# A change to a kernel

A Trainium2 kernel in Tile. Each change is traced through the code before it is run; then its result is given, and at the end why.

## The inputs

From the reference program:

~~~python
D_MODEL = 2048
BATCH = 1
SEQ = 256
DEPTH = 2
GRID_W = 64
CTX_LEN = 256
HEAD_DIM = 128
NA_HEADS = 8
NA_WIDTH = NA_HEADS * HEAD_DIM
NA_KH_MAX = 8
NA_KW = 16
S5_WIDTH = 1024
S5_GROUP = 16
S5_GROUPS = S5_WIDTH // S5_GROUP
S5_STATE = 64
DT_MIN = 1e-3
DT_MAX = 1e-1
GQA_HEADS = 16
GQA_KV_HEADS = 4
GQA_WIDTH = GQA_HEADS * HEAD_DIM
GQA_KV_WIDTH = GQA_KV_HEADS * HEAD_DIM
ROPE_THETA = 10000.0
Q_BLOCK = 128
EVEN_IN = 4 * NA_WIDTH + 2 * S5_WIDTH
EVEN_OUT = NA_WIDTH + S5_WIDTH
ODD_IN = 2 * GQA_WIDTH + 2 * GQA_KV_WIDTH
DN_ALPHA = (2 * DEPTH) ** 0.25
DN_BETA = (8 * DEPTH) ** -0.25
LN_EPS = 1e-6
RMS_EPS = 1e-6
kernel_name = "hybrid_natten_s5_gqa_flow_backbone"
~~~

The reference program's inputs, by name, type and shape:

~~~text
x: float32 [1, 256, 2048]
c: float32 [1, 2048]
ctx: float32 [1, 256, 2048]
c_ctx: float32 [2048]
ada_w: float32 [2, 2048, 6144]
ada_b: float32 [2, 6144]
ln_g: float32 [2, 2048]
ln_b: float32 [2, 2048]
ev_w_in: float32 [1, 2048, 6144]
ev_w_out: float32 [1, 2048, 2048]
na_rpb: float32 [1, 8, 15, 31]
s5_a_re: float32 [1, 2, 64, 64]
s5_a_im: float32 [1, 2, 64, 64]
s5_log_dt: float32 [1, 2, 64]
s5_b_re: float32 [1, 2, 64, 64, 16]
s5_b_im: float32 [1, 2, 64, 64, 16]
s5_c_re: float32 [1, 2, 64, 16, 64]
s5_c_im: float32 [1, 2, 64, 16, 64]
s5_d: float32 [1, 1024]
s5_glu_w: float32 [1, 1024, 1024]
s5_glu_b: float32 [1, 1024]
od_w_in: float32 [1, 2048, 5120]
od_w_out: float32 [1, 2048, 2048]
q_norm_g: float32 [1, 128]
k_norm_g: float32 [1, 128]
~~~

## The kernel

This version passes the check below. Parts that the changes do not touch are left out, as marked.

~~~python
import math
from contextlib import ExitStack
import numpy as np
import concourse.bass as bass
import concourse.tile as tile
from concourse import mybir
from concourse._compat import with_exitstack
from concourse.masks import make_identity
import concourse._compat as _compat
def _warn_once_fixed(msg, *args, **kwargs):
    kwargs.pop("level", None)
    pass
_compat.warn_once_per_call_stack = _warn_once_fixed
_compat.log.warn_once_per_call_stack = _warn_once_fixed
try:
    import concourse.bass as _b
    _b.log.warn_once_per_call_stack = _warn_once_fixed
except Exception:
# ... lines 19 to 25 left out
P = 128
D = 2048
T = 256
NT = 512
KT = D // P
HD = 128
SCALE = HD ** -0.5
ALPHA = 4.0 ** 0.25
EV_IN = 6144
OD_IN = 5120
NAH = 8
G = 64
GH = 32
Q = 8
NC_ = NT // Q
LN_EPS = 1e-6
# ... lines 42 to 51 stand in the diff
    bigp = ctx.enter_context(tc.tile_pool(name="bigp", bufs=1))
    mm = ctx.enter_context(tc.tile_pool(name="mm", bufs=2, space=bass.MemoryType.PSUM))
    bb = ctx.enter_context(tc.tile_pool(name="bb", bufs=6, space=bass.MemoryType.PSUM))
    dr = ctx.enter_context(tc.tile_pool(name="dr", bufs=1, space=bass.MemoryType.DRAM))
    ctx.enter_context(tc.manual_schedule())
    def bank():
        return bb.tile([P, 512], F32, name="b")
    def mbank():
        return mm.tile([P, 512], F32, name="m")
    def act(o, i, f=AF.Copy, **kw):
        return S.activation(o, i, f, **kw)
    ident = const.tile([P, P], F32, name="ident")
    make_identity(nc, ident)
    big_h = bigp.tile([P, KT, NT], F32R, name="big_h")
    big_l = bigp.tile([P, KT, NT], F32R, name="big_l")
    tabs = const.tile([P, 320], F32, name="tabs")
    SY.dma_start(tabs, A["consts"])
# ... lines 69 to 78 left out
    for r0, n, a in ((0, 16, A["c"]), (16, 16, A["c_ctx"]), (32, 16, A["ln_g"]), (48, 16, A["ln_b"]),
                     (64, 8, A["s5_glu_b"]), (72, 1, A["q_norm_g"]), (73, 1, A["k_norm_g"])):
        SY.dma_start(vrow[r0:r0 + n], dram(a, 0, [[P, n], [1, P]]))
    pv = mbank()
    PE.transpose(pv[:, :nrow], vrow, ident[:nrow, :nrow])
    vcol = const.tile([P, nrow], F32, name="vcol")
    V.tensor_copy(vcol, pv[:, :nrow])
    cst = const.tile([P, KT, 32], F32, name="cst")
# ... lines 87 to 99 left out
    mod = [const.tile([P, 2, 2, KT], F32, name=f"mod{l}") for l in range(2)]
    class Stream:
        def __init__(self):
            self.jobs, self.raw, self.tl = [], {}, {}
            self.i = self.nl = self.ns = 0
        def add(self, w, ld, k0, nk, c0, ncol):
            self.jobs.append((w, ld, k0, nk, c0, ncol))
        def load(self):
            w, ld, k0, nk, c0, ncol = self.jobs[self.nl]
            r = wpool.tile([P, 2048], F32, name="wraw")
            SY.dma_start(r[:, :nk * ncol].rearrange("p (k n) -> p k n", k=nk),
                         dram(w, k0 * P * ld + c0, [[ld, P], [P * ld, nk], [1, ncol]]))
            self.raw[self.nl] = r
            self.nl += 1
        def split(self):
            _, _, _, nk, _, ncol = self.jobs[self.ns]
            n = nk * ncol
            r = self.raw.pop(self.ns)
# ... lines 118 to 121 left out
            self.tl[self.ns] = (h[:, :n].rearrange("p (k n) -> p k n", k=nk),
                                l[:, :n].rearrange("p (k n) -> p k n", k=nk))
            self.ns += 1
        def ahead(self, nl):
            while self.nl < min(self.i + nl, len(self.jobs)) and self.nl < self.ns + 2:
                self.load()
        def get(self):
            i = self.i
            self.ahead(2)
            while self.ns < min(i + 2, len(self.jobs)):
                if self.ns >= self.nl:
                    self.load()
                self.split()
                self.ahead(3)
            self.i += 1
            return self.tl.pop(i)
    ws = Stream()
# ... lines 139 to 154 stand in the diff
    def mm3(ps, wh, wl, xh, xl, start, stop):
# ... lines 156 to 162 stand in the diff
        for k in range(nk):
# ... lines 164 to 170 stand in the diff
        for a, ko in enumerate(korder):
            wh, wl = ws.get()
            for t in range(2):
                c = t0 + t * P
                for k in range(8):
                    kk = ko * 8 + k
                    PE.matmul(ps[:, t, :], big_h[:, kk, c:c + P], wh[:, k, :],
                              start=(a == 0 and k == 0 and t == 0), stop=False, skip_group_check=True)
                    PE.matmul(ps[:, t, :], big_h[:, kk, c:c + P], wl[:, k, :],
                              start=False, stop=False, skip_group_check=True)
                    PE.matmul(ps[:, t, :], big_l[:, kk, c:c + P], wh[:, k, :], start=False,
                              stop=(a == 1 and k == 7), skip_group_check=True)
                    if k % 4 == 3:
                        pump()
        return ps
    adw = A["ada_w"]
    adb = A["ada_b"]
    def ada_columns(l, s, ps, row, n, base):
        for q in range(n // P):
            PE.transpose(ps[:, q * P:(q + 1) * P], row[:, q * P:(q + 1) * P], ident)
    def rsqrt(y, v, n, tmp):
        yi = y.bitcast(I32)
        V.tensor_scalar(yi, v.bitcast(I32), 1, None, op0=OP.logical_shift_right)
        V.tensor_scalar(yi, yi, -1.0, float(0x5F3759DF), op0=OP.mult, op1=OP.add)
        for _ in range(4):
            V.tensor_mul(tmp, y, y)
            V.scalar_tensor_tensor(tmp, tmp, -0.5, v, op0=OP.mult, op1=OP.mult)
            V.scalar_tensor_tensor(y, tmp, 1.5, y, op0=OP.add, op1=OP.mult)
    NA_ACC = 6
    UB = 4 * 1024
    for b in range(4):
        ws.add(W_IN, EV_IN, 4 * b, 4, UB, 512)
        ws.add(W_IN, EV_IN, 4 * b, 4, UB + 512, 256)
    for m in range(NA_ACC, 8):
        ws.add(W_IN, EV_IN, 0, KT, UB + m * P, P)
    for m in range(8):
        ws.add(W_IN, EV_IN, 0, KT, 5 * 1024 + m * P, P)
# ... lines 208 to 216 stand in the diff
            for ko in (1, 0):
                ws.add(W_OUT, D, ko * 8, 8, n * 256, 256)
    for half in range(2):
        for n in range(4):
            for ko in (0, 1):
                ws.add(X_IN, OD_IN, ko * 8, 8, 2048 + n * 256, 256)
    for hp in range(8):
        for ko in (0, 1):
            ws.add(X_IN, OD_IN, ko * 8, 8, hp * 256, 256)
        for hh in range(2):
            ws.add(X_IN, OD_IN, 0, KT, 3072 + (2 * hp + hh) * P, P)
    for n in range(8):
        for ko in (0, 1):
            ws.add(X_OUT, D, ko * 8, 8, n * 256, 256)
# ... lines 231 to 236 stand in the diff
        xs, ap_, brow = {}, {}, st.tile([1, 2 * D], F32, name="brow")
        SY.dma_start(brow, dram(adb, 0, [[2 * D, 1], [1, 2 * D]]))
        def load_x(b):
            t = st.tile([P, 4, 512], F32, name="xs")
            for i, a in enumerate((A["ctx"], A["x"])):
                SY.dma_start(t[:, 2 * i:2 * i + 2, :],
                             dram(a, b * 512, [[D, P], [P * D, 2], [1, 512]]))
            xs[b] = t
        def load_ada(b, kq):
            t = st.tile([P, 4, 2, 512], F32, name="adp", bufs=3)
            for s in range(2):
                SY.dma_start(t[:, :, s, :], dram(adw, kq * 4 * P * 3 * D + s * D + b * 512,
                                                 [[3 * D, P], [P * 3 * D, 4], [1, 512]]))
            ap_[b, kq] = t
        apsum = {}
        def ada_piece(b, kq):
            if kq == 0:
                apsum[b] = mbank()
            ps, t = apsum[b], ap_.pop((b, kq))
            for k in range(4):
                for j in range(4):
                    PE.matmul(ps[32 * j:32 * j + 32, :256], cst[:, kq * 4 + k, :],
                              t[:, k, j // 2, (j % 2) * 256:(j % 2) * 256 + 256],
                              start=(kq == 0 and k == 0), stop=False, tile_position=(0, 32 * j))
            if kq == 3:
                for j in range(4):
                    c0 = (j // 2) * D + b * 512 + (j % 2) * 256
                    PE.matmul(ps[32 * j:32 * j + 32, :256], ones, brow[:, c0:c0 + 256],
                              start=False, stop=True, tile_position=(0, 32 * j))
        def ada_done(b):
            ps = apsum.pop(b)
# ... lines 268 to 270 left out
            for q in range(2):
                PE.transpose(pt[:, q * P:(q + 1) * P], row[:, q * P:(q + 1) * P], ident)
# ... lines 273 to 277 left out
        def make_h(b):
            for kk in range(4):
                kt = 4 * b + kk
                ps = mbank()
                for t in range(4):
                    PE.transpose(ps[:, t * P:(t + 1) * P], xs[b][:, t, kk * P:(kk + 1) * P], ident)
                hf = st.tile([P, NT], F32, name="hf", bufs=2)
                for v, o in ((1, 0), (0, T)):
                    act(hf[:, o:o + T], ps[:, o:o + T], AF.Identity, scale=mod[0][:, 1, v, kt:kt + 1],
                        bias=mod[0][:, 0, v, kt:kt + 1])
                V.tensor_copy(big_h[:, kt, :], hf)
                V.tensor_sub(big_l[:, kt, :], hf, big_h[:, kt, :])
        acc = [bank() for _ in range(NA_ACC)]
        def first(b, i, wh, wl):
            ct = i % 4
            for k in range(4):
                kt = 4 * b + k
                mm3(acc[i], wh[:, k, ct * P:(ct + 1) * P], wl[:, k, ct * P:(ct + 1) * P],
                    big_h[:, kt, :], big_l[:, kt, :], kt == 0, kt == KT - 1)
# ... lines 297 to 300 left out
        ws.ahead(2)
        for b in range(4):
# ... lines 303 to 308 left out
            w = ws.get()
            for i in range(NA_ACC):
                if i == 4:
                    w = ws.get()
# ... lines 313 to 321 left out
    gbp = zs.enter_context(tc.tile_pool(name="gbp", bufs=1, side="right", reuse_waits="tile"))
    gb = gbp.tile([P, 8, NT], F32, name="gb")
    uvp = ExitStack()
    uev = uvp.enter_context(tc.tile_pool(name="uev", bufs=2, side="right", reuse_waits="tile"))
    def u_out(m, ps):
        up = uev.tile([P, Q, NC_], F32, name="up")
        act(up, ps.rearrange("p (j i) -> p i j", i=Q))
        GP.dma_start(Ud[m * P:(m + 1) * P, :], up.rearrange("p i j -> p (i j)"))
    for m in range(NA_ACC):
        u_out(m, acc[m])
    for m in range(NA_ACC, 8):
        u_out(m, aform(0, NT))
    uvp.close()
    ev = ph1.enter_context(tc.tile_pool(name="ev", bufs=1, side="right", reuse_waits="tile"))
    def s5_half(hf):
        g0 = hf * GH
        with tc.tile_pool(name=f"sp{hf}", bufs=1, side="right", reuse_waits="tile") as sp:
            yield from s5_body(hf, g0, sp)
    def s5_body(hf, g0, sp):
        sub = ExitStack()
        def subpool(nm):
            sub.close()
            return sub.enter_context(tc.tile_pool(name=f"{nm}{hf}", bufs=1, side="right", reuse_waits="tile"))
        U = sp.tile([P, GH, NC_], F32, name="U")
        St = sp.tile([P, NC_ + 1, 2, GH], F32, name="St")
        pw = sp.tile([P, 10, 2, GH], F32, name="pw")
        l8 = sp.tile([P, 2, GH], F32, name="l8")
        pe_t = sp.tile([P, 10, 2, GH], F32, name="pe_t")
        pd_t = sp.tile([P, 8, 2, GH], F32, name="pd_t")
        bbar = sp.tile([P, 2, GH + 1, 16], F32, name="bbar")
        par = {nm: sp.tile([P, GH, 16], F32, name="p" + nm) for nm in ("s5_c_re", "s5_c_im")}
# ... lines 353 to 379 stand in the diff
            PE.transpose(pa[:, s * GH:(s + 1) * GH], an[:, s].rearrange("g k p -> g (k p)"), ident[:GH, :GH])
        PE.transpose(pa[:16, 64:96], dn, ident[:GH, :GH])
        am = pp.tile([P, 2, GH], F32, name="am")
        act(am.rearrange("p s g -> p (s g)"), pa[:, :64])
        V.memset(dcol, 0.0)
        V.tensor_copy(dcol[:16], pa[:16, 64:96])
        ar, ai = am[:, 0], am[:, 1]
        yield
        def params(nm, isb):
            p = bank()
            t = nat.pop(nm)
            for c in range(16):
                src = t[:, c::16] if isb else t[:, c * P:(c + 1) * P]
                PE.transpose(p[:, c * GH:(c + 1) * GH], src, ident[:GH, :GH])
            o = par[nm] if nm in par else pp.tile([P, GH, 16], F32, name="p" + nm)
            act(o, p.rearrange("p (c g) -> p g c", c=16))
            par[nm] = o
# ... lines 397 to 401 left out
        def tl(nm, k=n):
            if nm not in names:
                names[nm] = pp.tile([P, k], F32, name="d_" + nm)
            return names[nm]
# ... lines 406 to 429 left out
        def vsincos(sn, cn, x, ta, tb, h):
# ... lines 431 to 433 left out
            prev = x
            for i in range(4):
# ... lines 436 to 441 left out
                V.scalar_tensor_tensor(h, ta, -c, prev, op0=OP.mult, op1=OP.add)
                prev = h
# ... lines 444 to 459 left out
        vexp(tl("dt"), ldt, tl("t0"), tl("t1"), tl("t2"))
        yield
        V.tensor_mul(tl("x"), ar, tl("dt"))
        vexp(tl("mag"), tl("x"), tl("t0"), tl("t1"), tl("t2"))
        yield
        V.tensor_mul(tl("x"), ai, tl("dt"))
        vsincos(tl("sn"), tl("cn"), tl("x"), tl("t0"), tl("t1"), tl("t2"))
# ... lines 467 to 471 left out
        den, nr, f = tl("t0"), tl("t1"), pp.tile([P, 2, GH], F32, name="f")
# ... lines 473 to 535 left out
        def drive(bt):
            gs = slice(4 * bt, 4 * bt + 4)
# ... lines 538 to 550 left out
            for g in range(4):
                for s in range(2):
                    o = ps[g // 2].rearrange("p (g s n) -> p g s n", g=2, s=2)[:, g % 2, s]
                    PE.transpose(o, d[:, s, g].rearrange("p c i -> p (c i)"), ident)
            dT = dp.tile([P, 4, 2, P], F32, name="dT", bufs=2)
            for i in range(2):
                act(dT[:, 2 * i:2 * i + 2].rearrange("p g s n -> p (g s n)"), ps[i])
            yield
            pw_ = bank().rearrange("p (g s j) -> p g s j", g=4, s=2)
            for g in range(4):
                for s in range(2):
                    PE.matmul(pw_[:64, g, s], dT[:, g, s, :64], U[:, 4 * bt + g], start=True, stop=True)
                    PE.matmul(pw_[64:, g, s].rearrange("p (b j) -> p b j", b=2), dT[:, g, s, 64:],
# ... lines 564 to 581 stand in the diff
        for j in range(NC_):
            t1 = cp.tile([P, 2, GH], F32, name="sc1", bufs=2)
            t2 = cp.tile([P, 2, GH], F32, name="sc2", bufs=2)
            V.tensor_mul(t1, St[:, j], l8r)
# ... lines 586 to 592 stand in the diff
            tmp = cp.tile([P, 16, 2, GH], F32, name="rtmp")
            act(tmp[64:], sv[:, :16])
            act(sv[:, :16], sv[:, 31:15:-1])
            act(sv[:, 16:], tmp[64:, ::-1])
            yield
        kpl = subpool("s5k")
        V.memset(zk, 0.0)
        V.tensor_copy(zk[:16, 0], ident[:16, :16])
        yout = {}
        def outp(bt):
            gs = slice(4 * bt, 4 * bt + 4)
# ... lines 604 to 621 left out
            for g in range(4):
                PE.matmul(k0[32 * g:32 * g + 32], di[:, g], zk.rearrange("p m c -> p (m c)"),
                          start=True, stop=False, tile_position=(0, 32 * g))
            for s in range(2):
                for g in range(4):
                    c0 = (4 * bt + g) * 16
                    PE.matmul(k0[32 * g:32 * g + 32], bf[:64, s, c0:c0 + 32],
                              e[:64, s, g, 0:8].rearrange("p m c -> p (m c)"),
                              start=False, stop=s == 1, tile_position=(0, 32 * g))
                for g in range(4):
                    c0 = (4 * bt + g) * 16
                    PE.matmul(k1[32 * g:32 * g + 32], bf[64:, s, c0:c0 + 32],
                              e[64:, s, g, 2:10].rearrange("p m c -> p (m c)"),
                              start=s == 0, stop=s == 1, tile_position=(64, 32 * g))
            kp = kpl.tile([P, 240], F32, name="kp", bufs=2)
# ... lines 637 to 649 stand in the diff
                gg = 4 * bt + g
                PE.matmul(py[:, g], tt[:, g], U[:, gg], start=True, stop=False)
                for s in range(2):
                    PE.matmul(py[:, g], e[:, s, g, 1:9].rearrange("p m c -> p (m c)"), St[:, :NC_, s, gg],
# ... lines 654 to 660 stand in the diff
        sub.close()
    def s5_all():
        for hf in range(2):
            yield from s5_half(hf)
    def twosilu(o, ps):
# ... lines 666 to 678 stand in the diff
    with tc.tile_pool(name="glu", bufs=1, side="right", reuse_waits="tile") as gp:
        zf = gp.tile([P, 8, NT], F32, name="zf")
        zh = gp.tile([P, 8, NT], F32R, name="zh")
        zl = gp.tile([P, 8, NT], F32R, name="zl")
# ... lines 683 to 689 stand in the diff
            V.tensor_mul(t, t, yt)
            act(t, t, AF.Tanh, scale=CG)
            act(yt, yt, scale=0.5)
            V.scalar_tensor_tensor(zf[:, m].rearrange("p (j i) -> p i j", i=Q), t, 1.0, yt,
                                   op0=OP.add, op1=OP.mult)
            act(zh[:, m], zf[:, m])
            V.tensor_sub(zl[:, m], zf[:, m], zh[:, m])
        gbh = const.tile([P, 8], F32, name="gbh")
        V.tensor_scalar(gbh, vcol[:, 64:72], 0.5, None, op0=OP.mult)
        for m in range(8):
            ps = aform(0, NT, 8, zh, zl)
            th = gp.tile([P, NT], F32, name="gth", bufs=2)
            act(th, ps, AF.Tanh, scale=0.5, bias=gbh[:, m:m + 1])
            V.scalar_tensor_tensor(gb[:, m], th, 1.0, gb[:, m], op0=OP.add, op1=OP.mult)
            V.tensor_mul(gb[:, m], gb[:, m], zf[:, m])
    ph2 = ExitStack()
    zap = zs.enter_context(tc.tile_pool(name="zap", bufs=1, side="right", reuse_waits="tile"))
    za = zap.tile([P, NAH, NT], F32, name="za")
    ap2 = ph2.enter_context(tc.tile_pool(name="ap2", bufs=2, side="right", reuse_waits="tile"))
    att = ph2.enter_context(tc.tile_pool(name="att", bufs=1, side="right", reuse_waits="tile"))
    def ada_quad(l, s):
        bt = ap2.tile([4, 2, 256], F32, name="abias", bufs=1)
        GP.dma_start(bt, dram(adb, l * 3 * D + s * D, [[256, 4], [1024, 2], [1, 256]]))
        ps = bank()
        for k in range(KT):
            for i in range(2):
                t = ap2.tile([P, 1024], F32, name="aw")
                SY.dma_start(t, dram(adw, (l * D + k * P) * 3 * D + s * D + i * 1024, [[3 * D, P], [1, 1024]]))
                yield
                for j in range(4):
                    PE.matmul(ps[32 * j:32 * j + 32, i * 256:i * 256 + 256], cst[:, k, :], t[:, j * 256:j * 256 + 256],
                              start=(k == 0 and i == 0), stop=False, tile_position=(0, 32 * j), skip_group_check=True)
        for j in range(4):
            PE.matmul(ps[32 * j:32 * j + 32], oh4[:, j], bt.rearrange("j i n -> j (i n)"), start=False, stop=True,
                      tile_position=(0, 32 * j), skip_group_check=True)
# ... lines 725 to 727 left out
        else:
# ... lines 729 to 732 left out
            for q in range(4):
                PE.transpose(pt[:, q * P:(q + 1) * P], row[:, q * P:(q + 1) * P], ident)
            ptv = pt.rearrange("p (i q j v) -> p i q j v", i=2, q=2, j=4)
            for v in range(2):
                for i in range(2):
                    V.tensor_scalar(mod[l][:, s, v, 8 * i:8 * i + 8].rearrange("p (j q) -> p q j", j=4),
                                    ptv[:, i, :, :, v], float(s), None, op0=OP.add)
            yield
    zpad = att.tile([56, P], F32, name="zpad")
    V.memset(zpad, 0.0)
    GP.dma_start(zpad[:, 48:79], dram(A["na_rpb"], 4 * 31, [[15 * 31, NAH], [31, 7], [1, 31]]))
    GP.dma_start(Rd, bass.AP(tensor=zpad.tensor, offset=zpad.offset + 63, ap=[[P, 56], [-1, 64], [1, 64]]))
    def load_bias(h):
# ... lines 746 to 752 stand in the diff
        h = att.tile([P, 512], F32R, name=o + "h", bufs=bufs)
        l = att.tile([P, 512], F32R, name=o + "l", bufs=bufs)
        act(h[:, :n], ps)
        V.tensor_sub(l[:, :n], ps, h[:, :n])
        return h, l
    def softmax_pt(pt, n, name):
        h = att.tile([P, 512], F32R, name=name + "h", bufs=1)
        l = att.tile([P, 512], F32R, name=name + "l", bufs=1)
# ... lines 761 to 771 stand in the diff
        vh, vl = hilo("v", pv_, bufs=1)
        yield
        V.tensor_add(bias.rearrange("p t (k c) -> p t k c", k=4), bias.rearrange("p t (k c) -> p t k c", k=4),
                     negm[:, None, None, :].to_broadcast([P, 2, 4, 64]))
        pl = [bank(), bank()]
        for t in range(2):
            c = T + t * P
            mm3(pl[t], qh[:, c:c + P], ql[:, c:c + P], kh, kl, True, True)
# ... lines 780 to 785 stand in the diff
        mx = att.tile([P, 4], F32, name="mx", bufs=2)
        sm = att.tile([P, 4], F32, name="sm", bufs=2)
        for t in range(2):
            act(pr[:, t, :T], pl[t][:, :T], scale=SCALE)
            V.scalar_tensor_tensor(pr[:, t, T:], pl[t][:, T:], SCALE, bias[:, t], op0=OP.mult, op1=OP.add)
        V.tensor_reduce(mx[:, 0:2], pr, axis=AX.X, op=OP.max)
        V.tensor_reduce(mx[:, 2:4], pc, axis=AX.X, op=OP.max)
        V.tensor_scalar(mx[:, 0:2], mx[:, 0:2], -1.0, None, op0=OP.mult)
        V.tensor_scalar(mx[:, 2:4], mx[:, 2:4], -SCALE, None, op0=OP.mult)
        yield
# ... lines 796 to 806 left out
        for kk in range(2):
            p = bank()
            for k_ in range(2):
                for t in range(2):
                    PE.transpose(p[:, k_ * T + t * P:k_ * T + (t + 1) * P],
                                 pr[:, t, (2 * kk + k_) * P:(2 * kk + k_ + 1) * P], ident)
            pts.append(p)
        p = bank()
        for k_ in range(2):
            for t in range(2):
                PE.transpose(p[:, k_ * T + t * P:k_ * T + (t + 1) * P], pr2[:, t, k_ * P:(k_ + 1) * P], ident)
        pts.append(p)
# ... lines 819 to 825 left out
            s_ = sp_[k_ // 2]
            mm3(po[:, T:], vh[:, k_ * P:(k_ + 1) * P], vl[:, k_ * P:(k_ + 1) * P],
                s_[0][:, k_ % 2], s_[1][:, k_ % 2], k_ == 0, k_ == 3)
        V.tensor_mul(za[:, h], po, gl)
        yield
    def gate_bcast(l, v, dst):
        for j in range(4):
            p = bank()
            PE.matmul(p, sel[32 * j:32 * j + 32, v, :], grow[32 * j:32 * j + 32, l, :], start=True, stop=True,
                      tile_position=(32 * j, 0))
# ... lines 836 to 849 stand in the diff
        c = slice(hf * T, hf * T + T)
        for kt in range(8, 16):
            act(big_h[:, kt, c], gb[:, kt - 8, c], scale=0.25)
            V.scalar_tensor_tensor(big_l[:, kt, c], gb[:, kt - 8, c], 0.25, big_h[:, kt, c], op0=OP.mult, op1=OP.subtract)
        for kt in range(8):
            act(big_h[:, kt, c], za[:, kt, c], scale=0.5)
            V.scalar_tensor_tensor(big_l[:, kt, c], za[:, kt, c], 0.5, big_h[:, kt, c], op0=OP.mult, op1=OP.subtract)
    zs.close()
    ph3 = ExitStack()
    op = ph3.enter_context(tc.tile_pool(name="op", bufs=1, side="right", reuse_waits="tile"))
    gate = op.tile([P, 2, D], F32, name="gate0")
    for v in range(2):
        for _ in gate_bcast(0, v, gate[:, v]):
            pass
    a1 = const.tile([P, 2, KT], F32, name="a1")
    b1 = const.tile([P, 2, KT], F32, name="b1")
# ... lines 866 to 868 left out
        V.tensor_add(b1[:, v], b1[:, v], mod[1][:, 0, v])
    def norm_stats(tt_, st_, mv, n):
        for t in range(2):
            V.bn_aggr(mv[:, t], st_[:, t])
        ve = small.tile([P, 2], F32, name="ve")
        rs = small.tile([P, 2], F32, name="rs")
        tm = small.tile([P, 2], F32, name="tm")
        V.tensor_scalar(ve, mv[:, :, 1], LN_EPS, None, op0=OP.add)
        rsqrt(rs, ve, 2, tm)
        return rs
    def layer0_half(hf):
        src = (A["ctx"], A["x"])[hf]
        v = 1 - hf
        t = op.tile([P, 2, D], F32, name="t0")
        st_ = op.tile([P, 2, 8, 6], F32, name="st0", bufs=2)
        for n in range(8):
            cs = slice(n * 256, n * 256 + 256)
            xp = op.tile([P, 2, 256], F32, name="xp", bufs=2)
            GP.dma_start(xp, dram(src, n * 256, [[D, P], [P * D, 2], [1, 256]]))
            ps = bform(hf * T, (1, 0))
            V.tensor_mul(t[:, :, cs], ps, gate[:, v, None, cs].to_broadcast([P, 2, 256]))
            V.scalar_tensor_tensor(t[:, :, cs], xp, ALPHA, t[:, :, cs], op0=OP.mult, op1=OP.add)
            for i in range(2):
                V.bn_stats(st_[:, i, n], t[:, i, cs])
        return t, st_
    def norm_h1(hf, t, st_):
        v = 1 - hf
        mv = op.tile([P, 2, 2], F32, name="mv", bufs=2)
        rs = norm_stats(t, st_, mv, D)
        for i in range(2):
            V.tensor_scalar(t[:, i], t[:, i], mv[:, i, 0:1], rs[:, i:i + 1], op0=OP.subtract, op1=OP.mult)
        if hf == 1:
            GP.dma_start(Nd.rearrange("t p n -> p t n"), t)
        yield
        for k2 in range(8):
            p = bank().rearrange("p (k t n) -> p k t n", k=2, t=2)
            for k_ in range(2):
                kt = 2 * k2 + k_
                for i in range(2):
                    PE.transpose(p[:, k_, i], t[:, i, kt * P:(kt + 1) * P], ident)
            hx = op.tile([P, 2, T], F32, name="hx", bufs=2)
            for k_ in range(2):
                kt = 2 * k2 + k_
                act(hx[:, k_], p[:, k_].rearrange("p t n -> p (t n)"), AF.Identity, scale=a1[:, v, kt:kt + 1],
                    bias=b1[:, v, kt:kt + 1])
            c = slice(hf * T, hf * T + T)
            V.tensor_copy(big_h[:, 2 * k2:2 * k2 + 2, c], hx)
# ... lines 916 to 922 stand in the diff
        pass
    ph3.close()
    ph4 = ExitStack()
    l1 = ph4.enter_context(tc.tile_pool(name="l1", bufs=1, side="right", reuse_waits="tile"))
    kTh = l1.tile([P, 4, NT], F32R, name="kTh")
    kTl = l1.tile([P, 4, NT], F32R, name="kTl")
    vh = l1.tile([P, 4, 512], F32R, name="vh")
    vl = l1.tile([P, 4, 512], F32R, name="vl")
    grows = l1.tile([P, 2, P], F32, name="grows")
    for i, nm in enumerate(("q_norm_g", "k_norm_g")):
        SY.dma_start(grows[:, i], dram(A[nm], 0, [[0, P], [1, P]]))
# ... lines 934 to 941 left out
    w1 = ph4.enter_context(tc.tile_pool(name="w1", bufs=2, side="right", reuse_waits="tile"))
# ... lines 943 to 946 left out
        V.tensor_reduce(ss, sq, axis=AX.X, op=OP.add)
# ... lines 948 to 961 left out
    def k_done(hf, n, ps):
        p4 = ps.rearrange("p t (h d) -> p (t h) d", h=2)
        r = rms(p4)
        kn = w1.tile([P, 4, P], F32, name="kn")
        V.tensor_mul(kn, p4, r[:, :, None].to_broadcast([P, 4, P]))
        kf = w1.tile([P, 2, 2, P], F32, name="kf")
        if hf == 0:
            V.tensor_mul(kf.rearrange("p t h d -> p (t h) d"), kn, grows[:, 1, None, :].to_broadcast([P, 4, P]))
        else:
            rope(kf, kn.rearrange("p (t h) d -> p t h d", t=2), 1)
        yield
        p = bank()
        for h in range(2):
            for t_ in range(2):
                PE.transpose(p[:, h * T + t_ * P:h * T + (t_ + 1) * P], kf[:, t_, h], ident)
        o = slice(hf * T, hf * T + T)
        pv2 = p.rearrange("p (h t) -> p h t", h=2)
        act(kTh[:, 2 * n:2 * n + 2, o], pv2)
        V.tensor_sub(kTl[:, 2 * n:2 * n + 2, o], pv2, kTh[:, 2 * n:2 * n + 2, o])
        yield
    for hf in range(2):
# ... lines 983 to 989 stand in the diff
                act(vh[:, 2 * hf:2 * hf + 2, o], ps)
                V.tensor_sub(vl[:, 2 * hf:2 * hf + 2, o], ps, vh[:, 2 * hf:2 * hf + 2, o])
    drain()
    def l1_pair(hp, qp, gl):
        qs, qf = qp
        p = bank()
        for h in range(2):
            for t_ in range(2):
                PE.transpose(p[:, h * T + t_ * P:h * T + (t_ + 1) * P], qf[:, t_, h], ident)
# ... lines 999 to 1003 left out
        for h in range(2):
            hd = 2 * hp + h
# ... lines 1006 to 1011 left out
            pr = w1.tile([P, 2, NT], F32, name="pr1", bufs=1)
# ... lines 1013 to 1016 left out
            V.scalar_tensor_tensor(mx, mx, -1.0, qs[:, h::2], op0=OP.mult, op1=OP.mult)
            for t_ in range(2):
                act(pr[:, t_], pl[t_], AF.Exp, bias=mx[:, t_:t_ + 1], scale=qs[:, 2 * t_ + h:2 * t_ + h + 1],
# ... lines 1020 to 1025 left out
            for kk in range(2):
                p = bank()
                for k_ in range(2):
                    for t_ in range(2):
                        PE.transpose(p[:, k_ * T + t_ * P:k_ * T + (t_ + 1) * P],
# ... lines 1031 to 1035 left out
                V.tensor_sub(pl_, pv3, ph)
                pts.append((ph, pl_))
            yield
            po = bank()
            for k_ in range(4):
                s_ = pts[k_ // 2]
                o = slice(kv * P, kv * P + P)
                mm3(po[:, :T], vh[:, k_, o], vl[:, k_, o], s_[0][:, k_ % 2], s_[1][:, k_ % 2], k_ == 0, k_ == 3)
            zt = w1.tile([P, T], F32, name="zt")
            V.tensor_mul(zt, po[:, :T], gl[h])
# ... lines 1046 to 1051 stand in the diff
        qs = w1.tile([P, 4], F32, name="qs")
        V.tensor_scalar(qs, r, SCALE, None, op0=OP.mult)
        qf = w1.tile([P, 2, 2, P], F32, name="qf")
        rope(qf, ps.rearrange("p t (h d) -> p t h d", h=2), 0)
        gl = []
        for h in range(2):
            pg = aform(T, T)[:, :T]
            th = w1.tile([P, T], F32, name="th1")
            act(th, pg, AF.Tanh, scale=0.5)
# ... lines 1061 to 1067 stand in the diff
        gate1 = fp.tile([P, D], F32, name="gate1")
        for _ in gate_bcast(1, 0, gate1):
            pass
        t = fp.tile([P, 2, D], F32, name="t1")
        st_ = fp.tile([P, 2, 8, 6], F32, name="st1")
        for n in range(8):
            cs = slice(n * 256, n * 256 + 256)
            xp = fp.tile([P, 2, 256], F32, name="xp1", bufs=2)
            GP.dma_start(xp, dram(Nd, n * 256, [[D, P], [P * D, 2], [1, 256]]))
            gbr = fp.tile([P, 2, 256], F32, name="gbr", bufs=2)
            GP.dma_start(gbr[:, 0], dram(A["ln_g"], n * 256, [[0, P], [1, 256]]))
            GP.dma_start(gbr[:, 1], dram(A["ln_b"], n * 256, [[0, P], [1, 256]]))
# ... lines 1080 to 1084 left out
            for i in range(2):
                V.bn_stats(st_[:, i, n], t[:, i, cs])
        gf = fp.tile([P, 2, D], F32, name="gf")
        GP.dma_start(gf[:, 0], dram(A["ln_g"], D, [[0, P], [1, D]]))
        GP.dma_start(gf[:, 1], dram(A["ln_b"], D, [[0, P], [1, D]]))
        mv = fp.tile([P, 2, 2], F32, name="mv1")
        rs2 = norm_stats(t, st_, mv, D)
        for cc in range(2):
            cs = slice(cc * 1024, cc * 1024 + 1024)
            for i in range(2):
# ... lines 1095 to 1098 left out
                SY.dma_start(dram(out, i * P * D + cc * 1024, [[D, P], [1, 1024]]), t[:, i, cs])
_INS = ["x", "c", "ctx", "c_ctx", "ada_w", "ada_b", "ln_g", "ln_b", "ev_w_in", "ev_w_out", "na_rpb",
        "s5_a_re", "s5_a_im", "s5_log_dt", "s5_b_re", "s5_b_im", "s5_c_re", "s5_c_im", "s5_d",
        "s5_glu_w", "s5_glu_b", "od_w_in", "od_w_out", "q_norm_g", "k_norm_g"]
_OUTS = [((1, 256, 2048), "float32")]
def _constants():
# ... lines 1105 to 1109 left out
    inv = (np.float32(10000.0) ** (-np.arange(32, dtype=np.float32) / np.float32(32))).astype(np.float32)
# ... lines 1111 to 1115 left out
def kernel(**inputs):
# ... lines 1117 to 1120 left out
    for name in _INS:
        a = np.ascontiguousarray(inputs[name])
        arrays[f"in_{name}_dram"] = a
        args[name] = nc.dram_tensor(f"in_{name}_dram", a.shape, mybir.dt.from_np(a.dtype), kind="ExternalInput").ap()
    a = _constants()
    arrays["in_consts_dram"] = a
    args["consts"] = nc.dram_tensor("in_consts_dram", a.shape, F32, kind="ExternalInput").ap()
    (shape, dtype), = _OUTS
    out = nc.dram_tensor("out_0_dram", shape, mybir.dt.from_np(np.dtype(dtype)), kind="ExternalOutput").ap()
# ... lines 1130 to 1133 left out
~~~

## The check

Each version is built for the chip and then run in the instruction-level simulator with its race detector on. The run must end, and the outputs must be finite and agree with the reference within bounds. A version can fail by a data race, a semaphore race, a deadlock, NaN or inf, wrong values, a read of memory that it has not written, or a refusal by the build. The simulator fills memory that was never written with NaN and refuses most reads of bytes that still belong to an earlier tile. Tile gives a tile its slot at its first write; tiles of one tag take their slots in the order in which the code first writes them, while other ready work may be reordered; a deadlock over slots is found when the kernel is built.

## Change 1, to the kernel above

~~~diff
--- before.py
+++ after.py
@@ -42,10 +42,64 @@
 RMS_EPS = 1e-6
 def dram(t, offset, ap):
     return bass.AP(tensor=t.tensor, offset=t.offset + offset, ap=ap)
+class Clock:
+    def __init__(self):
+        self.t = {"pe": 0.0, "dve": 0.0, "act": 0.0}
+        self.last = ("pe", 0.0)
+        self.ready = 0.0
+    def now(self):
+        return self.t["pe"]
+    def add(self, e, cost):
+        if e == "pe":
+            self.t[e] += cost
+        else:
+            le, lt = self.last
+            self.t[e] = max(self.t[e], self.t["pe"], lt if le != e else 0.0) + cost
+        self.last = (e, self.t[e])
+        self.ready = max(self.ready, self.t[e])
+    def wait(self, us):
+        self.ready = max(self.ready, self.t["pe"]) + us
+def _free(ap):
+    n = 1
+    for d in ap.shape[1:]:
+        n *= d
+    return n
+class Timed:
+    def __init__(self, eng, kind, clock):
+        self.eng, self.kind, self.clock = eng, kind, clock
+    def __getattr__(self, name):
+        f = getattr(self.eng, name)
+        kind, clock = self.kind, self.clock
+        def call(*a, **kw):
+            r = f(*a, **kw)
+            if kind == "dma":
+                clock.ready = max(clock.ready, clock.last[1], clock.t["pe"]) + 3.0
+                return r
+            o = a[0]
+            n = _free(o)
+            if kind == "pe":
+                if name == "transpose":
+                    c = 0.108
+                elif a[1].dtype == F32R:
+                    c = max(n, 256) * 0.000422
+                else:
+                    c = 4 * max(n, 64) * 0.00042 / (4 if "tile_position" in kw else 1)
+            elif kind == "dve":
+                two = name in ("tensor_copy", "tensor_scalar", "memset")
+                c = 0.075 + n * (0.00055 if two else 0.00105)
+                if name == "tensor_reduce":
+                    c = 0.075 + _free(a[1]) * 0.00105
+            else:
+                c = 0.1 + n * 0.00084
+            clock.add(kind, c)
+            return r
+        return call
 @with_exitstack
 def backbone(ctx: ExitStack, tc: tile.TileContext, A, out):
     nc = tc.nc
-    V, S, PE, GP, SY = nc.vector, nc.scalar, nc.tensor, nc.gpsimd, nc.sync
+    clock = Clock()
+    V, S, PE = Timed(nc.vector, "dve", clock), Timed(nc.scalar, "act", clock), Timed(nc.tensor, "pe", clock)
+    GP, SY = Timed(nc.gpsimd, "dma", clock), Timed(nc.sync, "dma", clock)
     const = ctx.enter_context(tc.tile_pool(name="const", bufs=1))
     small = ctx.enter_context(tc.tile_pool(name="small", bufs=3))
     wpool = ctx.enter_context(tc.tile_pool(name="wpool", bufs=2))
@@ -139,16 +193,33 @@
     W_IN, W_OUT, W_GLU = A["ev_w_in"], A["ev_w_out"], A["s5_glu_w"]
     X_IN, X_OUT = A["od_w_in"], A["od_w_out"]
     bg = []
-    def pump(n=1):
-        for _ in range(n):
-            for g in list(bg):
-                try:
-                    next(g)
-                except StopIteration:
-                    bg.remove(g)
+    def background(g):
+        bg.append([g, clock.now()])
+        return bg[-1]
+    def force(b, done=lambda: False):
+        while b in bg and not done():
+            step(b)
+    def step(b):
+        clock.ready = clock.now()
+        clock.last = ("pe", clock.now())
+        try:
+            next(b[0])
+            b[1] = clock.ready + 0.2
+        except StopIteration:
+            bg.remove(b)
+    def pump():
+        more = True
+        while more:
+            more = False
+            for b in list(bg):
+                if b[1] <= clock.now():
+                    step(b)
+                    more = True
     def drain():
         while bg:
-            pump()
+            b = min(bg, key=lambda b: b[1])
+            clock.t["pe"] = max(clock.t["pe"], b[1])
+            step(b)
     def seq(*gens):
         for g in gens:
             yield from g
@@ -156,7 +227,7 @@
         PE.matmul(ps, wh, xh, start=start, stop=False)
         PE.matmul(ps, wh, xl, start=False, stop=False)
         PE.matmul(ps, wl, xh, start=False, stop=stop)
-    def aform(t0, n, nk=KT, xh=None, xl=None, rate=1):
+    def aform(t0, n, nk=KT, xh=None, xl=None):
         xh, xl = (big_h, big_l) if xh is None else (xh, xl)
         wh, wl = ws.get()
         ps = mbank()
@@ -164,7 +235,7 @@
             mm3(ps[:, :n], wh[:, k, :], wl[:, k, :], xh[:, k, t0:t0 + n], xl[:, k, t0:t0 + n],
                 k == 0, k == nk - 1)
             if k % 3 == 2:
-                pump(rate)
+                pump()
         return ps
     def bform(t0, korder=(0, 1)):
         ps = mbank().rearrange("p (t n) -> p t n", t=2)
@@ -208,9 +279,11 @@
     for m in range(8):
         ws.add(W_IN, EV_IN, 0, KT, 3 * 1024 + m * P, P)
     for m in range(8):
+        ws.add(W_IN, EV_IN, 0, KT, 2 * 1024 + m * P, P)
+    for m in range(8):
         ws.add(W_GLU, 1024, 0, 8, m * P, P)
     for h in range(NAH):
-        for s in range(3):
+        for s in range(2):
             ws.add(W_IN, EV_IN, 0, KT, s * 1024 + h * P, P)
     for half in range(2):
         for n in range(8):
@@ -231,6 +304,7 @@
     Ud = dr.tile([1024, 512], F32, name="Ud")
     Yd = [dr.tile([P, 512], F32, name=f"Yd{m}") for m in range(8)]
     Gd = [dr.tile([P, 512], F32, name=f"Gd{m}") for m in range(8)]
+    Vd = [dr.tile([P, 512], F32, name=f"Vd{m}") for m in range(8)]
     Nd = dr.tile([2, P, D], F32, name="Nd")
     Rd = dr.tile([NAH * 7, 64, 64], F32, name="Rd")
     with tc.tile_pool(name="st", bufs=1, side="right", reuse_waits="tile") as st:
@@ -353,27 +427,27 @@
         dcol = sp.tile([32, GH], F32, name="dcol")
         zk = sp.tile([32, 8, 16], F32, name="zk")
         pp = subpool("s5p")
-        GP.dma_start(U, dram(Ud, g0 * 16 * 512, [[64, P], [16 * 512, GH], [1, 64]]))
+        SY.dma_start(U, dram(Ud, g0 * 16 * 512, [[64, P], [16 * 512, GH], [1, 64]]))
         nat = {}
         def load_nat(nm):
             t = pp.tile([GH, 2048], F32, name="nat")
             if "_b_" in nm:
-                GP.dma_start(t.rearrange("g (k n) -> g k n", k=2),
+                SY.dma_start(t.rearrange("g (k n) -> g k n", k=2),
                              dram(A[nm], g0 * 1024, [[1024, GH], [G * 1024, 2], [1, 1024]]))
             else:
                 for k in range(2):
-                    GP.dma_start(t.rearrange("g (c k p) -> g c k p", c=16, k=2)[:, :, k],
+                    SY.dma_start(t.rearrange("g (c k p) -> g c k p", c=16, k=2)[:, :, k],
                                  dram(A[nm], (k * G + g0) * 1024, [[1024, GH], [64, 16], [1, 64]]))
             nat[nm] = t
         ldt = pp.tile([P, GH], F32, name="ldt")
         for k in range(2):
-            GP.dma_start(ldt[64 * k:64 * k + 64], dram(A["s5_log_dt"], k * G + g0, [[0, 64], [1, GH]]))
+            SY.dma_start(ldt[64 * k:64 * k + 64], dram(A["s5_log_dt"], k * G + g0, [[0, 64], [1, GH]]))
         an = pp.tile([GH, 2, 2, 64], F32, name="an")
         for s, nm in enumerate(("s5_a_re", "s5_a_im")):
-            GP.dma_start(an[:, s], dram(A[nm], g0 * 64, [[64, GH], [G * 64, 2], [1, 64]]))
+            SY.dma_start(an[:, s], dram(A[nm], g0 * 64, [[64, GH], [G * 64, 2], [1, 64]]))
         load_nat("s5_b_re")
         dn = pp.tile([GH, 16], F32, name="dn")
-        GP.dma_start(dn, dram(A["s5_d"], g0 * 16, [[16, GH], [1, 16]]))
+        SY.dma_start(dn, dram(A["s5_d"], g0 * 16, [[16, GH], [1, 16]]))
         yield
         pa = bank()
         for s in range(2):
@@ -564,18 +638,26 @@
                               revj(U[:, 4 * bt + g]), start=True, stop=True)
             act(St[:, 1:, :, gs].rearrange("p j s g -> p g s j"), pw_)
             yield
-        def both(fs):
+        def both(fs, width=2):
             live = []
             fs = list(fs)
             while fs or live:
-                if fs and len(live) < 2:
-                    live.append(fs.pop(0))
-                for g in list(live):
-                    try:
-                        next(g)
-                    except StopIteration:
-                        live.remove(g)
+                while fs and len(live) < width:
+                    live.append([fs.pop(0), clock.now()])
+                b = min(live, key=lambda b: b[1])
+                if b[1] > clock.now():
+                    clock.ready = b[1]
                     yield
+                    continue
+                clock.ready = clock.now()
+                clock.last = ("pe", clock.now())
+                try:
+                    next(b[0])
+                    b[1] = clock.ready + 0.2
+                except StopIteration:
+                    live.remove(b)
+                clock.ready = clock.now()
+                yield
         yield from both(drive(bt) for bt in range(8))
         cp = subpool("s5c")
         l8r = pw[:, 8, 0][:, None, :].to_broadcast([P, 2, GH])
@@ -586,7 +668,7 @@
             V.tensor_mul(t2, St[:, j, ::-1], l8)
             V.tensor_add(t1, t1, St[:, j + 1])
             V.tensor_add(St[:, j + 1], t1, t2)
-            if j % 3 == 2:
+            if j % 2 == 1:
                 yield
         for b in range(2):
             sv = St[64:, 32 * b:32 * b + 32]
@@ -637,13 +719,12 @@
             act(kp[:, 112:], k0)
             act(kp[:, :112], k1[:, :112])
             V.tensor_add(kp[:, 112:128], kp[:, 112:128], k1[:, 112:])
+            yield
             tt = kpl.tile([P, 4, P], F32, name="tt", bufs=2)
             for g in range(4):
                 src = bass.AP(tensor=kp.tensor, offset=kp.offset + 32 * g * 240 + 112,
                               ap=[[240, 16], [-16, 8], [1, P]])
-                GP.dma_start(tt[:, g], src)
-            yield
-            yield
+                SY.dma_start(tt[:, g], src)
             yield
             py = bank()[:, :256].rearrange("p (g j) -> p g j", g=4)
             for g in range(4):
@@ -654,7 +735,8 @@
                               start=False, stop=s == 1)
             ys = kpl.tile([P, 4, NC_], F32, name="ys", bufs=2)
             act(ys, py)
-            GP.dma_start(dram(Yd[hf * 4 + bt // 2], (bt % 2) * 256, [[512, P], [1, 256]]),
+            yield
+            SY.dma_start(dram(Yd[hf * 4 + bt // 2], (bt % 2) * 256, [[512, P], [1, 256]]),
                          ys.rearrange("p g j -> p (g j)"))
             yield
         yield from both(outp(bt) for bt in range(8))
@@ -666,13 +748,17 @@
         th = ev.tile([P, NT], F32, name="th")
         act(th[:, :ps.shape[1]], ps, AF.Tanh, scale=0.5)
         V.scalar_tensor_tensor(o, th[:, :ps.shape[1]], 1.0, ps, op0=OP.add, op1=OP.mult)
-    bg.append(s5_all())
+    background(s5_all())
     for m in range(8):
-        twosilu(gb[:, m], aform(0, NT, rate=3))
+        twosilu(gb[:, m], aform(0, NT))
     for m in range(8):
         gt = ev.tile([P, NT], F32, name="gt")
-        twosilu(gt, aform(0, NT, rate=3))
+        twosilu(gt, aform(0, NT))
         GP.dma_start(Gd[m], gt)
+    for m in range(8):
+        gt = ev.tile([P, NT], F32, name="gt")
+        act(gt, aform(0, NT))
+        GP.dma_start(Vd[m], gt)
     drain()
     ph1.close()
     CG = math.sqrt(2.0 / math.pi)
@@ -683,7 +769,7 @@
         for m in range(8):
             yt = gp.tile([P, Q, NC_], F32, name="yt", bufs=2)
             for i in range(Q):
-                GP.dma_start(yt[:, i], dram(Yd[m], i * 16 * 512, [[64, 8], [512, 16], [1, 64]]))
+                SY.dma_start(yt[:, i], dram(Yd[m], i * 16 * 512, [[64, 8], [512, 16], [1, 64]]))
             t = gp.tile([P, Q, NC_], F32, name="gt1", bufs=2)
             act(t, yt, AF.Square)
             V.tensor_scalar(t, t, 0.044715, 1.0, op0=OP.mult, op1=OP.add)
@@ -746,7 +832,7 @@
         t = att.tile([P, 2, T], F32, name="bias", bufs=1)
         for qt in range(2):
             for r in range(2):
-                GP.dma_start(t[64 * r:64 * r + 64, qt].rearrange("p (k c) -> p k c", k=4),
+                SY.dma_start(t[64 * r:64 * r + 64, qt].rearrange("p (k c) -> p k c", k=4),
                              dram(Rd, (h * 7 + 3 - 2 * qt - r) * 4096, [[64, 64], [4096, 4], [1, 64]]))
         return t
     def hilo(o, ps, n=512, bufs=1):
@@ -761,11 +847,14 @@
         act(h, pt)
         V.tensor_sub(l, pt, h)
         return h.rearrange("p (k q) -> p k q", k=2), l.rearrange("p (k q) -> p k q", k=2)
-    def na_head(h, q, k, vT):
+    def na_head(h, q, k):
         (qh, ql), (kh, kl) = q, k
         bias = load_bias(h)
         gl = att.tile([P, NT], F32, name="gl")
-        GP.dma_start(gl, Gd[h])
+        SY.dma_start(gl, Gd[h])
+        vT = att.tile([P, NT], F32, name="vT")
+        SY.dma_start(vT, Vd[h])
+        yield
         pv_ = bank()
         for t in range(4):
             PE.transpose(pv_[:, t * P:(t + 1) * P], vT[:, t * P:(t + 1) * P], ident)
@@ -780,6 +869,7 @@
         pc = bank().rearrange("p (t k) -> p t k", t=2)
         for t in range(2):
             mm3(pc[:, t], qh[:, t * P:(t + 1) * P], ql[:, t * P:(t + 1) * P], kh[:, :T], kl[:, :T], True, True)
+        scored.add(h)
         yield
         pr = att.tile([P, 2, NT], F32, name="pr")
         pr2 = att.tile([P, 2, T], F32, name="pr2")
@@ -836,14 +926,16 @@
             act(dst.rearrange("p (i j n) -> p j i n", i=2, j=4)[:, j], p.rearrange("p (i n) -> p i n", i=2))
             yield
     adag = seq(ada_quad(0, 2), ada_quad(1, 0), ada_quad(1, 1), ada_quad(1, 2))
-    bg.append(adag)
+    background(adag)
+    scored = set()
+    prev = None
     for h in range(NAH):
-        q = hilo("q", aform(0, NT))
+        ps = aform(0, NT)
+        force(prev, lambda: h - 1 in scored)
+        q = hilo("q", ps)
         k = hilo("k", aform(0, NT))
-        ps = aform(0, NT)
-        vT = att.tile([P, NT], F32, name="vT")
-        act(vT, ps)
-        bg.append(na_head(h, q, k, vT))
+        force(prev)
+        prev = background(na_head(h, q, k))
     drain()
     ph2.close()
     for hf in range(2):
@@ -916,7 +1008,7 @@
             V.tensor_sub(big_l[:, 2 * k2:2 * k2 + 2, c], hx, big_h[:, 2 * k2:2 * k2 + 2, c])
             yield
     t, st_ = layer0_half(0)
-    bg.append(norm_h1(0, t, st_))
+    background(norm_h1(0, t, st_))
     t, st_ = layer0_half(1)
     drain()
     for _ in norm_h1(1, t, st_):
@@ -983,7 +1075,7 @@
         for n in range(4):
             ps = bform(hf * T)
             if n < 2:
-                bg.append(k_done(hf, n, ps))
+                background(k_done(hf, n, ps))
                 pump()
             else:
                 o = slice((n - 2) * 256, (n - 1) * 256)
@@ -1046,6 +1138,7 @@
             act(big_h[:, hd, :T], zt, scale=0.5)
             V.scalar_tensor_tensor(big_l[:, hd, :T], zt, 0.5, big_h[:, hd, :T], op0=OP.mult, op1=OP.subtract)
             yield
+    prev = None
     for hp in range(8):
         ps = bform(T)
         r = rms(ps.rearrange("p t (h d) -> p (t h) d", h=2))
@@ -1061,7 +1154,8 @@
             g_ = w1.tile([P, T], F32, name=f"gl1{h}")
             V.scalar_tensor_tensor(g_, th, 1.0, pg, op0=OP.add, op1=OP.mult)
             gl.append(g_)
-        bg.append(l1_pair(hp, (qs, qf), gl))
+        force(prev)
+        prev = background(l1_pair(hp, (qs, qf), gl))
     drain()
     ph4.close()
     with tc.tile_pool(name="fin", bufs=1, side="right", reuse_waits="tile") as fp:
~~~

### Trace

1. The hunks, in order.
- `Clock`, `Timed`: host-side cost model wrapping the engines.
- `background`, `force`, `step`, `pump`, `drain`: generators step by modelled time; `aform` loses `rate`.
- Weight jobs: eight v jobs move before `W_GLU`; two jobs per head.
- New DRAM tiles `Vd[0..7]`, [128, 512] fp32.
- S5 loads, `tt`, `Yd`, `yt`, bias, `gl` move from `GP` to `SY`.
- `both` reschedules; the scan yields every 2 steps; `outp` moves yields, affecting `kp`, `tt`, `ys` (bufs=2), tag "b" (6 banks).
- A third loop writes `gt`, then `Vd[m]`.
- `na_head` loads `vT` and sets `scored`; the head loop forces `prev`.
- `k_done`, `norm_h1` go through `background`; `l1_pair` gets `force(prev)`.

2. Does `Timed` raise on any call? It calls `f` first and returns `r`. Printed compute calls pass the output as `a[0]`; matmul reads `a[1].dtype`, and `tensor_reduce(mx[:, 0:2], pr, ...)` has `pr` positional. Calls in left-out lines cannot be checked.

3. Do the new helpers terminate? `force(None, ...)`: `None in bg` is False, so h=0 and hp=0 skip. `b in bg` compares [generator, time] lists, and the generators differ. In `step`, `b[1] = clock.ready + 0.2`, with `clock.ready` starting at `now()`. Every `add` and DMA raises `ready` to at least PE time, so `b[1] > now()` afterwards and `pump` ends. `drain` lifts PE time to `b[1]` before each step. Inside `both`, a waiting child sets `clock.ready = b[1]` and yields; the next outer step comes at or after `b[1] + 0.2`, so the child runs. `scored` is bound by `scored = set()` before any `na_head` steps.

4. Do jobs and `ws.get()` calls still match? Jobs: gb (5·1024) ×8, gate (3·1024) ×8, v (2·1024) ×8, GLU ×8, then q_h, k_h. Consumers: `twosilu(gb)` ×8, `Gd` ×8, `Vd` ×8, GLU ×8, then two `aform` per head. For h=7, q takes column 896 and k takes 1920. The old s=2 column `2*1024 + h*P` equals the new job m=h, so `Vd[h]` holds the former `vT`. `big_h` is next written after `ph2.close()`.

5. Who writes `Vd`? `act(gt, aform(0, NT))` fills all 512 columns from PSUM, legal for ScalarE. `GP.dma_start(Vd[m], gt)` copies SBUF to DRAM. Trip m+1 takes the single "gt" slot only after that DMA releases it. `SY.dma_start(vT, Vd[h])` reads the same tile by name, on another queue; the tile dependency gives the wait, and `drain()` and the GLU block lie between in program order.

6. Are the moved DMAs legal on `SY`? All are fp32 to fp32 without accumulate. The Trainium skill, "DMA: Bandwidth & Descriptors", ties only cast and accumulate to GpSimd and limits this path to 65,535 descriptors per engine. The largest, `U`, has 128×32 runs of 256 B, 4096 in all. The `tt[:, g]` source `[[240,16],[-16,8],[1,P]]` takes partitions from dim 0 and spans columns 112−112=0 up to 112+127=239, inside `kp`'s 240. `ldt` repeats its source, which that page allows.

7. Can the shared sync queue close a cycle with weight loads? A `wraw` load waits for an earlier `split`; `ahead` holds `nl < ns + 2`, so the split freeing its slot is already issued. A data wait points backwards in program order. A cycle therefore needs a slot whose freeing reader comes later in the code, which steps 8 to 11 test.

8. `outp` slots. At most two are live in `both`, and `kp`, `tt`, `ys` each have two slots. When bt finishes, its `tt` DMAs, `py` matmuls and `Yd` store are all issued; only then does bt+2 start. If bt+1 finishes first, bt+2 takes the slot bt+1 released. For bt=7 the store goes to `Yd[hf*4+3]` at column offset 256. PSUM: `k0`, `k1` are read by `act` and `tensor_add` before the new yield, and `py` by `act(ys, py)` before its yield. In `drive`, two `ps` banks are read before the yield and `pw_` within its segment. The main line here uses "m" banks and tags "th", "gt" in `ev`, apart from these. The allocation of `e` is left out.

9. The scan's new yield falls after `V.tensor_add(St[:, j + 1], t1, t2)`; at j=1, 33 and 63 no `sc1` or `sc2` tile is open across it.

10. Head loop, h=1. The q `aform` pumps head 0. `force(prev, lambda: h - 1 in scored)` runs head 0 through the `pl` and `pc` products, the printed readers of q and k. Then `hilo("q", ps)` takes the single "qh" slot with all readers already issued, and `hilo("k")` likewise. `ps` holds one "m" bank meanwhile, and `na_head` prints only `bank()`. `force(prev)` ends head 0 before head 1 is queued, so "bias", "gl", "vT", "vh", "pr" never have two owners. At h=7 `drain()` finishes both generators. "vT" keeps its pool and size. Banks: `pl` 2 and `pc` 1 are held, later `pts` 3 and `po` 1; `adag` holds one across 32 yields plus `pt`. When three `pts` are taken, `pl` has been read by the `act` and `scalar_tensor_tensor` lines. The exp that reads `pc`, and the place of `po`, are left out. Slots come from a free pool, so the long-held `adag` bank blocks only itself; with one head live the printed peak is 3+1+2 = 6.

11. Layer 1. `k_done(hf, 0)` reads `ps` in `rms` and `V.tensor_mul(kn, p4, ...)`, both in its first segment. Is that issued before the "m" slot is reused? `background` stamps `now()`, and the `pump()` right after finds `b[1] <= now()`, so it runs at once. Can two `k_done` overlap? Tags `kn`, `kf` have two slots and n<2; a late segment of half 0 is pumped 8 times per `bform` across two more `bform` calls, about 10 modelled µs each (96 × 0.108).

12. `l1_pair`, hp=1. Main writes `qs`, `qf`, `gl10`, `gl11` into second slots while pair 0 runs; `force(prev)` closes pair 0 before hp=2 needs the first slots. Pair hp writes `big_h[:, hd, :T]`, while `bform(T)` and `aform(T, T)` read columns T and up, so the ranges are disjoint. The k/v loop's own reads of `:T`, by `bform(0)`, come earlier in program order. `norm_h1(0)` likewise writes `:T` against `bform(T)`; the slot for the second "t0" with bufs=1 needs a check: `layer0_half(1)` writes `t0` after its first `bform`, and `norm_h1(0)` reads it over eight later segments.

13. Following that up. Pool `op` has bufs=1 and `t0` names no `bufs`. The first `V.tensor_mul(t[:, :, cs], ...)` of half 1 needs the slot, which frees only after all eight transpose segments of `norm_h1(0)` are issued. Before the change, `bform`'s 8 pumps stepped the generator 8 times of 9 segments, so some were already late; yet PE transposes of k2=7 need only a bank freed by ACT, and DVE could block safely. Now: segment 0 runs at the first pump and costs two DVE `tensor_scalar` of 1.2 µs plus stats, about 4 µs. Each k2 segment then costs PE 0.43, ACT 0.63, DVE 0.36+0.61, plus 0.2, about 2.2 µs. One `bform` lasts 10.4 µs plus transposes, so roughly k2=0..3 are issued before the `tensor_mul`. The remaining segments come after it.

14. With manual scheduling DVE stops at that `tensor_mul` until the old `t0` is released. Release needs the transposes of k2=4..7. Each segment's `act(hx...)` needs an "hx" slot, two in number, freed by DVE copies queued behind the blocked write. k2=4 and 5 get slots; the `act` of k2=6 blocks. Transposes need only "b" banks: six exist, so k2=6 and 7 still get banks. PE must reach them, though. They are pumped in the second `bform`, which has the second "m" slot, but its `ws.get()` splits weights in left-out lines; if segments slip into the third `bform`, its bank waits on the blocked `tensor_mul`. Four segments take about 9 µs against 10.4, but modelled DVE time now includes main-line work, about 2 µs per n, and splits of 2048 columns (2.2 µs on DVE, 1.8 on ACT, each get). That pushes each segment out, so fewer than eight fit within two `bform` calls.

15. Forecast. Steps 2 to 12 close. The one-slot `t0` is first written while its earlier readers are still unissued. The late transposes sit on PE behind third-`bform` matmuls, whose "m" slot waits on the blocked DVE write. That is a slot cycle, which should be found at build; the count of segments is an estimate.

Verdict before the run: it deadlocks (chance of passing: 30 in 100).

### Result

The version deadlocked.

~~~text
DeadlockException: Deadlock detected!
Tile xp_9817 (needed by I-9818, InstDMACopy from kernel.py::74) is waiting for a slot of tag 'xp' (without tag= or offset=, a tile's tag is its name) of pool 'op' (bufs=2); all of that tag's slots are held by xp_9534, xp_9682.
Tile t0_9532 (needed by I-9678, InstTensorTensor from kernel.py::74) is waiting for a slot of tag 't0' (without tag= or offset=, a tile's tag is its name) of pool 'op' (bufs=1); all of that tag's slots are held by t0_8610.
Tile wraw_9753 (needed by I-9754, InstDMACopy from kernel.py::74) is waiting for a slot of tag 'wraw' (without tag= or offset=, a tile's tag is its name) of pool 'wpool' (bufs=2); all of that tag's slots are held by wraw_9618, wraw_9689.
If the tiles on a line above must be live at the same time, raise bufs= for their tag or give some of them another tag.
  line 1224, in kernel: with tile.TileContext(nc) as tc:
~~~

## Trying a fix

Steps 13 to 15 found it: t0_9532, needed by I-9678, waits for the one slot of 't0' in 'op', held by t0_8610; xp_9817 and wraw_9753 are stuck too. The repair must issue every norm_h1(0) segment before half 1's first write, whatever the modelled clock says.

~~~diff
--- before.py
+++ after.py
@@ -979,4 +979,5 @@
             GP.dma_start(xp, dram(src, n * 256, [[D, P], [P * D, 2], [1, 256]]))
             ps = bform(hf * T, (1, 0))
+            force(prev)
             V.tensor_mul(t[:, :, cs], ps, gate[:, v, None, cs].to_broadcast([P, 2, 256]))
             V.scalar_tensor_tensor(t[:, :, cs], xp, ALPHA, t[:, :, cs], op0=OP.mult, op1=OP.add)
@@ -1009,5 +1010,5 @@
             yield
     t, st_ = layer0_half(0)
-    background(norm_h1(0, t, st_))
+    prev = background(norm_h1(0, t, st_))
     t, st_ = layer0_half(1)
     drain()
~~~

After the first bform of half 1, force(prev) issues all remaining transposes of the old t0 before tensor_mul asks for the slot. The forced segments need only 'b' banks and two 'hx' slots, freed in engine order; the single 'm' bank held by ps is outside them. In half 0 prev is head 7's entry, already out of bg, so nothing happens. Layer 1 pairs are already forced. Left-out lines and a race hidden by the build failure remain risks. Chance of passing: 82 in 100.

The patched version passed the check.

The run confirms that forcing half 0's segments before half 1's first `t0` write ends the wait; the patched version was not run on a chip. It cures the fault but adds more order than needed: "must issue every norm_h1(0) segment" is false, since the passing kernel issued k2=7 after that write. The interleaving of the forced segments' transposes with later `bform` matmuls on TensorE is given up. The printed code shows no second such place.

## Why change 1 failed

The rule is Tile's: a tile gets its slot at its first write, and a slot is free only after all readers of the earlier tile have run. Before the change, every `pump()` stepped every generator once, so eight of the nine working segments came before half 1's write. Only k2=7 followed, at the first pump of the second `bform`, behind matmuls whose weights `get` had split before that write. With the change the segments are stepped by modelled time, so more of them fall after that write. The slot then waits for transposes that TensorE reaches only behind work that waits, directly or through the weight splits, for the blocked write.

On a chip. The build stops while the instructions are being ordered, so no program exists and nothing reaches a chip.

The trace in hindsight. Steps 12 and 13 found the one-slot `t0`; step 14 gave the cycle. The wait on an "m" slot in the third `bform` (steps 14 and 15) is enough for a cycle, but the message lists no wait for that tag, and it is not needed if `split` uses VectorE: the second `ws.get()` of the second `bform` would already block; those lines are left out. Step 7's "already issued" holds for `wraw`: it is in the message, but likely only behind the `t0` wait. Steps 13 and 14 rested on estimated model times and on guessed split engines; 96 × 0.108 = 10.4, 8 pumps and 9 segments recount correctly. Step 13's "roughly k2=0..3" is likely too high: the numbers from wraw_9618 to I-9678 leave room for the load, 48 matmuls and one k2 segment, and those from xp_9534 to wraw_9618 for the stats segment only, so likely just k2=0 came before the write. Step 14's "about 2 µs per n" of main-line VectorE work recounts to about 1.4. The failing run bears out that segments fall too late. The pass of the patched version settles steps 2, 8, 10 and 11 in the simulator.

To carry over. When a change alters how often background generators are stepped, check each tag, whatever its `bufs`, of which the main line takes a slot again while a generator still reads the earlier tile in it. Count which of those reads are written after the new tile's first write, and what they queue behind.
